# Start-up order of the ScalarE stream with an early activation warm-up, narrower output pieces, and small clean-ups of group tests

A Trainium2 kernel in raw Bass, reviewed for correctness before it was run.

## The reference

~~~python
import jax, jax.numpy as jnp
from jax import lax
import numpy as np
D_MODEL = 4096
BATCH = 1
SEQ = 256
DEPTH = 1
MEM_LEN = 256
HEAD_DIM = 128
DIL_GROUPS = ((128, 1), (512, 4), (2048, 16))
ATTN_WIDTH = 3 * D_MODEL // 8
CONV_WIDTH = 3 * D_MODEL // 8
XATTN_WIDTH = D_MODEL // 4
MIX_WIDTH = ATTN_WIDTH + CONV_WIDTH + XATTN_WIDTH
N_ATTN_HEADS = ATTN_WIDTH // HEAD_DIM
HEADS_PER_DIL = N_ATTN_HEADS // len(DIL_GROUPS)
N_XATTN_HEADS = 4
XATTN_HEAD_DIM = XATTN_WIDTH // N_XATTN_HEADS
CONV_K = 3
IN_COLS = 4 * ATTN_WIDTH + 4 * CONV_WIDTH + 2 * XATTN_WIDTH
BLOCK = 128
ROPE_THETA = 10000.0
EPS = 1e-6
NEG_INF = -1e30
kernel_name = "hybrid_dilated_conv_memory_layer"
def rms_norm(x, g):
    x32 = x.astype(jnp.float32)
    y = x32 * lax.rsqrt(jnp.mean(x32 * x32, axis=-1, keepdims=True) + EPS)
    return (y * g.astype(jnp.float32)).astype(x.dtype)
def rope(x, pos):
    half = x.shape[-1] // 2
    inv = 1.0 / (ROPE_THETA ** (jnp.arange(half, dtype=jnp.float32) / half))
    ang = pos.astype(jnp.float32)[:, None] * inv[None, :]
    cos = jnp.cos(ang)[:, None, :]
    sin = jnp.sin(ang)[:, None, :]
    x32 = x.astype(jnp.float32)
    x1, x2 = x32[..., :half], x32[..., half:]
    return jnp.concatenate([x1 * cos - x2 * sin, x2 * cos + x1 * sin], axis=-1).astype(x.dtype)
def dilated_window_attention(q, k, v, window, dilation):
    b, s, h, dh = q.shape
    steps = window // dilation
    L = s // dilation
    nb = -(-L // BLOCK)
    Lp = nb * BLOCK
    bd = b * dilation
    def to_sub(t):
        t = t.reshape(b, L, dilation, h, dh).transpose(0, 2, 1, 3, 4).reshape(bd, L, h, dh)
        return jnp.pad(t, ((0, 0), (0, Lp - L), (0, 0), (0, 0)))
    def band(t):
        tp = jnp.pad(t, ((0, 0), (BLOCK, 0), (0, 0), (0, 0))).reshape(bd, nb + 1, BLOCK, h, dh)
        return jnp.concatenate([tp[:, :-1], tp[:, 1:]], axis=2)
    qb = to_sub(q).reshape(bd, nb, BLOCK, h, dh)
    kb = band(to_sub(k))
    vb = band(to_sub(v))
    scores = jnp.einsum('znqhd,znkhd->znhqk', qb, kb,
                        preferred_element_type=jnp.float32) * (dh ** -0.5)
    qi = jnp.arange(BLOCK)[:, None]
    kk = jnp.arange(2 * BLOCK)[None, :]
    dist = qi + BLOCK - kk
    key_pos = (jnp.arange(nb)[:, None, None] - 1) * BLOCK + kk[None]
    valid = (dist >= 0) & (dist <= steps) & (key_pos >= 0)
    scores = jnp.where(valid[None, :, None], scores, NEG_INF)
    lse = jax.nn.logsumexp(scores, axis=-1)
    p = jnp.exp(scores - lse[..., None])
    out = jnp.einsum('znhqk,znkhd->znqhd', p.astype(v.dtype), vb)
    out = out.reshape(b, dilation, Lp, h, dh)[:, :, :L].transpose(0, 2, 1, 3, 4).reshape(b, s, h, dh)
    lse = lse.transpose(0, 1, 3, 2).reshape(b, dilation, Lp, h)[:, :, :L]
    lse = lse.transpose(0, 2, 1, 3).reshape(b, s, h)
    return out, lse
def short_conv(u, w):
    s = u.shape[1]
    up = jnp.pad(u, ((0, 0), (CONV_K - 1, 0), (0, 0)))
    y = up[:, 0:s] * w[0]
    for j in range(1, CONV_K):
        y = y + up[:, j:j + s] * w[j]
    return y
def memory_cross_attention(q, mk, mv):
    scores = jnp.einsum('bshd,bmhd->bhsm', q, mk,
                        preferred_element_type=jnp.float32) * (q.shape[-1] ** -0.5)
    p = jax.nn.softmax(scores, axis=-1)
    return jnp.einsum('bhsm,bmhd->bshd', p.astype(mv.dtype), mv)
def setup_inputs(seed: int = 0) -> dict:
    key = jax.random.key(seed)
    ks = jax.random.split(key, 10)
    f32 = jnp.float32
    x = jax.random.normal(ks[0], (BATCH, SEQ, D_MODEL), f32)
    mem = jax.random.normal(ks[1], (BATCH, MEM_LEN, D_MODEL), f32)
    pre_norm = 1.0 + 0.05 * jax.random.normal(ks[2], (DEPTH, D_MODEL), f32)
    w_in = jax.random.normal(ks[3], (DEPTH, D_MODEL, IN_COLS), f32) * D_MODEL ** -0.5
    conv_w = jax.random.normal(ks[4], (DEPTH, CONV_K, CONV_WIDTH), f32) * CONV_K ** -0.5
    mem_norm = 1.0 + 0.05 * jax.random.normal(ks[5], (DEPTH, D_MODEL), f32)
    w_mem_kv = jax.random.normal(ks[6], (DEPTH, D_MODEL, 2 * XATTN_WIDTH), f32) * D_MODEL ** -0.5
    w_out = jax.random.normal(ks[7], (DEPTH, MIX_WIDTH, D_MODEL), f32) * MIX_WIDTH ** -0.5
    post_norm = 1.0 + 0.05 * jax.random.normal(ks[8], (DEPTH, D_MODEL), f32)
    return {"x": x, "mem": mem, "pre_norm": pre_norm, "w_in": w_in, "conv_w": conv_w,
            "mem_norm": mem_norm, "w_mem_kv": w_mem_kv, "w_out": w_out,
            "post_norm": post_norm}
def reference(x, mem, pre_norm, w_in, conv_w, mem_norm, w_mem_kv, w_out, post_norm):
    b, s, _ = x.shape
    m_len = mem.shape[1]
    pos = jnp.arange(s)
    mem_pos = jnp.arange(m_len)
    sizes = (ATTN_WIDTH,) * 4 + (CONV_WIDTH,) * 4 + (XATTN_WIDTH,) * 2
    split_pts = [int(c) for c in np.cumsum(sizes)[:-1]]
    for layer in range(DEPTH):
        h = rms_norm(x, pre_norm[layer])
        proj = h @ w_in[layer]
        q_a, k_a, v_a, z_a, u_c, b_c, c_c, z_c, q_x, z_x = jnp.split(proj, split_pts, axis=-1)
        q_a = rope(q_a.reshape(b, s, N_ATTN_HEADS, HEAD_DIM), pos)
        k_a = rope(k_a.reshape(b, s, N_ATTN_HEADS, HEAD_DIM), pos)
        v_a = v_a.reshape(b, s, N_ATTN_HEADS, HEAD_DIM)
        outs, lses = [], []
        for g, (window, dil) in enumerate(DIL_GROUPS):
            sl = slice(g * HEADS_PER_DIL, (g + 1) * HEADS_PER_DIL)
            o, l = dilated_window_attention(q_a[:, :, sl], k_a[:, :, sl], v_a[:, :, sl], window, dil)
            outs.append(o)
            lses.append(l)
        o = jnp.stack(outs, axis=2)
        alpha = jax.nn.softmax(jnp.stack(lses, axis=2), axis=2)
        y_attn = (o * alpha[..., None].astype(o.dtype)).reshape(b, s, ATTN_WIDTH)
        y_attn = y_attn * jax.nn.silu(z_a)
        y_conv = b_c * short_conv(c_c * u_c, conv_w[layer]) * jax.nn.silu(z_c)
        mkv = rms_norm(mem, mem_norm[layer]) @ w_mem_kv[layer]
        mk, mv = jnp.split(mkv, 2, axis=-1)
        mk = rope(mk.reshape(b, m_len, N_XATTN_HEADS, XATTN_HEAD_DIM), mem_pos)
        mv = mv.reshape(b, m_len, N_XATTN_HEADS, XATTN_HEAD_DIM)
        qx = rope(q_x.reshape(b, s, N_XATTN_HEADS, XATTN_HEAD_DIM), pos + m_len)
        y_x = memory_cross_attention(qx, mk, mv).reshape(b, s, XATTN_WIDTH) * jax.nn.silu(z_x)
        y = jnp.concatenate([y_attn, y_conv, y_x], axis=-1) @ w_out[layer]
        x = x + rms_norm(y, post_norm[layer])
    return x
_drawn_inputs = setup_inputs
def setup_inputs(seed=0):
    import zlib
    import numpy as np
    out = dict(_drawn_inputs(seed))
    spreads = {}
    factors = {'mem_norm': 8.0}
    for name, (base, spread) in spreads.items():
        noise = np.random.default_rng([zlib.crc32(name.encode()), seed]).standard_normal(out[name].shape)
        drawn = base * np.exp(spread * noise) if base else spread * noise
        out[name] = __import__('jax').numpy.asarray(drawn.astype(out[name].dtype))
    for name, factor in factors.items():
        out[name] = (out[name] * factor).astype(out[name].dtype)
    return out
~~~

## The kernel before

This version passed the check below.

Parts that the change does not touch are left out, as marked.

~~~python
import concourse.bass as bass
from concourse import mybir
from contextlib import ExitStack
F32 = mybir.dt.float32
F32R = mybir.dt.float32r
ALU = mybir.AluOpType
ACT = mybir.ActivationFunctionType
AX_X = mybir.AxisListType.X
P = 128
D = 4096
HALVES = 2
TOK = 256
KT = D // P
COLS = 512
RING = 4
CH = 16
PIECES = D // COLS
ATTN_W = CONV_W = 3 * D // 8
X_W = D // 4
HEAD = 128
XHEAD = 256
DILS = 3
HPG = COLS // HEAD
XPG = COLS // XHEAD
KEYS = P + TOK
TAPS = 3
EPS = 1e-6
SCALE = float(HEAD) ** -0.5
XSCALE = float(XHEAD) ** -0.5
LOWEST = -3.0e38
G_MEM, G_X, G_ATTN, G_CONV, G_OUT, G_END = 0, 4, 8, 20, 32, 40
COL_X = 4 * ATTN_W + 4 * CONV_W
OUT_ORDER = [(j + 12) % CH for j in range(CH)]
IN_ORDER = list(range(CH))
Y_CONV, Y_X = ATTN_W // P, (ATTN_W + CONV_W) // P
OUT_COLS = 1024
OUT_PIECES = D // OUT_COLS
PE_CUT = 8
EW_CUT = 12
V_PRE, V_MEM, V_CONV = 0, KT, 2 * KT
N_VEC = 2 * KT + TAPS * CONV_W // P
def hybrid_layer(nc, x, mem, pre_norm, w_in, conv_w, mem_norm, w_mem_kv, w_out, post_norm,
                 ident_in, rope_local, rope_q, rope_mem, masks, out):
    x_t = x.rearrange("a (h p) d -> p (a h) d", p=P)
    mem_t = mem.rearrange("a (h p) d -> p (a h) d", p=P)
    out_t = out.rearrange("a (h p) d -> p (a h) d", p=P)
    w_in_t = w_in.rearrange("a (c t p) n -> p (a c) t n", t=2, p=P)
    w_mem_t = w_mem_kv.rearrange("a (c t p) n -> p (a c) t n", t=2, p=P)
    w_out_t = w_out.rearrange("a (c t p) n -> p (a c) t n", t=2, p=P)
    with ExitStack() as ctx:
        KB = 1024
        base = -(-nc.sbuf_base // 64) * 64
        def at(name, kb, shape, dt=F32):
            return nc.alloc_sbuf_tensor_at(name, shape, dt, offset=base + int(kb * KB))
        x_hi = at("x_hi", 0, [P, KT, TOK], F32R)
        x_lo = at("x_lo", 32, [P, KT, TOK], F32R)
        y_norm = at("y_norm", 0, [P, HALVES, D])
        x_res = at("x_res", 32, [P, HALVES, D])
        y_hi = at("y_hi", 64, [P, KT, TOK], F32R)
        y_lo = at("y_lo", 96, [P, KT, TOK], F32R)
# ... lines 61 to 72 left out
        sig = at("sig", 116, [P, HALVES, COLS])
        raw = at("raw", 128, [P, RING, 2, COLS])
        w_hi = at("w_hi", 144, [P, RING, 2, COLS], F32R)
        w_lo = at("w_lo", 160, [P, RING, 2, COLS], F32R)
        mk_t = at("mk_t", 176, [P, 2 * 4, TOK])
        mv_s = at("mv_s", 184, [P, HALVES, 2, COLS])
        att = at("att", 176, [P, DILS, HALVES, COLS])
        conv_p = at("conv_p", 188, [P, HALVES, COLS])
        piece = at("piece", 188, [P, 2, HALVES, COLS])
        conv_y = at("conv_y", 192, [P, 4, TOK])
        rot = at("rot", 196, [P, HALVES, COLS])
        b_s = at("b_s", 196, [P, HALVES, COLS])
        rot2 = at("rot2", 200, [P, COLS])
        g_post = at("g_post", 176, [P, D])
        ident = at("ident", 202, [P, P])
        vecs = at("vecs", 202.5, [P, N_VEC])
        cs_mem = at("cs_mem", 203, [P, 2, HALVES, XHEAD // 2])
        vec_rows = at("vec_rows", 205, [N_VEC, P])
        st = at("st", 207, [P, 192])
        squares = at("squares", 205, [P, HALVES, COLS], mybir.dt.bfloat16)
        mem_sq, x_sq, y_sq = (st[:, o:o + 16].rearrange("p (h c) -> p h c", h=2) for o in (0, 16, 32))
        row_sum, row_ms, row_rms = st[:, 48:50], st[:, 50:52], st[:, 52:54]
        mem_rstd, x_rstd, y_rstd = (st[:, o:o + 2] for o in (54, 56, 58))
        row_max, neg_max, row_exp, row_inv = (st[:, o:o + 8] for o in (64, 72, 80, 88))
        all_neg, all_sum, all_w = (st[:, o:o + 24].rearrange("p (g r) -> p g r", g=DILS)
                                   for o in (96, 120, 144))
        min_neg, den, den2 = (st[:, o:o + 8] for o in (168, 176, 184))
        acc = ctx.enter_context(nc.psum_tensor("acc", [P, 2, HALVES, COLS], F32))
        work = ctx.enter_context(nc.psum_tensor("work", [P, 4, COLS], F32))
        def sem(name):
            return ctx.enter_context(nc.semaphore(name))
        raw_landed = [sem(f"raw_landed{s}") for s in range(RING)]
        slot_seen = sem("slot_seen")
        hi_ready, lo_ready, chunks_used = sem("hi_ready"), sem("lo_ready"), sem("chunks_used")
        acc_free = [sem("acc_free0"), sem("acc_free1")]
        vecs_landed = sem("vecs_landed")
        const_landed, mem_tab_landed, tab_landed = sem("const_landed"), sem("mem_tab_landed"), sem("tab_landed")
        mask_landed, post_landed = sem("mask_landed"), sem("post_landed")
        vecs_turned, vecs_ready = sem("vecs_turned"), sem("vecs_ready")
        first_landed = [sem("first_landed0"), sem("first_landed1")]
        piece_landed = [sem("piece_landed0"), sem("piece_landed1")]
        piece_turned, piece_hi, piece_lo = sem("piece_turned"), sem("piece_hi"), sem("piece_lo")
        rms_step, rstd_ready = sem("rms_step"), sem("rstd_ready")
        rot_step, rot_ready, turned, turned_copied = (
            sem("rot_step"), sem("rot_ready"), sem("turned"), sem("turned_copied"))
        max_ready, sum_kept = sem("max_ready"), sem("sum_kept")
        scored, masked, neg_ready, exp_ready = sem("scored"), sem("masked"), sem("neg_ready"), sem("exp_ready")
        inv_ready = sem("inv_ready")
        probs_turned, probs_copied, mixed = sem("probs_turned"), sem("probs_copied"), sem("mixed")
        sig_ready, gated = sem("sig_ready"), sem("gated")
        fin_turned, fin_hi, fin_lo = sem("fin_turned"), sem("fin_hi"), sem("fin_lo")
        fac_min = sem("fac_min")
        fac_step, fac_exp, fac_ready, att_scaled = (
            sem("fac_step"), sem("fac_exp"), sem("fac_ready"), sem("att_scaled"))
        p_turned, tap2_ready, tap1_ready, conv_ready, y_mul = (
            sem("p_turned"), sem("tap2_ready"), sem("tap1_ready"), sem("conv_ready"), sem("y_mul"))
        tile_done = sem("tile_done")
        sq_ready, y_ready, out_ready, out_landed = (
            sem("sq_ready"), sem("y_ready"), sem("out_ready"), sem("out_landed"))
        def chunk_no(n, j):
            return n * CH + j
        def group_done(n):
            return n * CH + CH
        def piece_slot(m):
            return 1 - m % 2 if m < PIECES else 1
        def piece_wait(eng, m):
            if m < 2:
                eng.wait_ge(first_landed[m], 16)
            else:
                loads = m // 2 if m < PIECES else PIECES // 2 + (m - PIECES)
                eng.wait_ge(piece_landed[piece_slot(m)], 16 * loads)
        def piece_source(m):
            source = mem_t if m < PIECES else x_t
            return source[:, :, m % PIECES * COLS:(m % PIECES + 1) * COLS]
        def halves_out(n, par, halves):
            return n + (2 - par + halves)
        block = ctx.enter_context(nc.Block())
        @block.sync
        def _(sp):
            sp.dma_start(ident[:], ident_in).then_inc(const_landed, 16)
            for m in range(2):
                sp.dma_start(piece[:, piece_slot(m)], piece_source(m)).then_inc(first_landed[m], 16)
                sp.dma_start(raw[:, m], w_mem_t[:, m, :, 0:COLS]).then_inc(raw_landed[m], 16)
            for j in range(2, CH):
                if j >= RING:
                    sp.wait_ge(lo_ready, j - (RING - 1))
                sp.dma_start(raw[:, j % RING], w_mem_t[:, j, :, 0:COLS]).then_inc(raw_landed[j % RING], 16)
            def load_group(n, weights, col, order):
                for j in range(CH):
                    s = j % RING
                    sp.wait_ge(lo_ready, chunk_no(n, j) - (RING - 1))
                    sp.sem_inc(slot_seen, 1)
                    sp.dma_start(raw[:, s], weights[:, order[j], :, bass.ds(col, COLS)]
                                 ).then_inc(raw_landed[s], 16)
            for n, col in ((1, X_W), (2, COLS), (3, X_W + COLS)):
                load_group(n, w_mem_t, col, IN_ORDER)
            with sp.Fori(0, 2) as i:
                load_group(i * 2 + G_X, w_in_t, i * COLS + COL_X, IN_ORDER)
                load_group(i * 2 + (G_X + 1), w_in_t, i * COLS + (COL_X + X_W), IN_ORDER)
            with sp.Fori(0, DILS) as i:
                for part in range(4):
                    load_group(i * 4 + (G_ATTN + part), w_in_t, i * COLS + part * ATTN_W, IN_ORDER)
            with sp.Fori(0, 3) as i:
                for step, part in enumerate((0, 2, 1, 3)):
                    load_group(i * 4 + (G_CONV + step), w_in_t,
                               i * COLS + (4 * ATTN_W + part * CONV_W), IN_ORDER)
            with sp.Fori(0, 8) as i:
                load_group(i + G_OUT, w_out_t, i * COLS, OUT_ORDER)
            pieces = 0
            for h in range(HALVES):
                for q in range(OUT_PIECES):
                    pieces += 1
                    sp.wait_ge(out_ready, pieces)
                    sp.dma_start(out_t[:, h, q * OUT_COLS:(q + 1) * OUT_COLS],
                                 y_norm[:, h, q * OUT_COLS:(q + 1) * OUT_COLS]).then_inc(out_landed, 16)
            sp.wait_ge(out_landed, 16 * pieces)
        @block.gpsimd
        def _(pool_q):
            pool_q.dma_start(cs_mem[:], rope_mem).then_inc(mem_tab_landed, 16)
            for m in range(2, 2 * PIECES):
                pool_q.wait_ge(piece_lo, m - 1 if m <= PIECES else m)
                s = piece_slot(m)
                pool_q.dma_start(piece[:, s], piece_source(m)).then_inc(piece_landed[s], 16)
            pool_q.wait_ge(chunks_used, group_done(G_X - 1))
            pool_q.dma_start(cs_q[:], rope_q).then_inc(tab_landed, 16)
            pool_q.dma_start(cs_local[:], rope_local).then_inc(tab_landed, 16)
            pool_q.dma_start(mask[:], masks[0]).then_inc(mask_landed, 16)
            for g in range(1, DILS):
                pool_q.wait_ge(masked, 4 * g)
                pool_q.dma_start(mask[:], masks[g]).then_inc(mask_landed, 16)
            pool_q.wait_ge(chunks_used, group_done(G_OUT - 1))
            pool_q.dma_start(x_res[:], x_t).then_inc(post_landed, 16)
            pool_q.wait_ge(fin_lo, 16)
            pool_q.dma_start(g_post[:], post_norm.partition_broadcast(P)).then_inc(post_landed, 16)
        @block.tensor
        def _(pe):
            def turn_piece(src, banks, done):
                for t in range(4):
                    for h in range(HALVES):
                        last = nc.tensor.transpose(
                            work[:, banks[t // 2], (t % 2) * TOK + h * P:(t % 2) * TOK + (h + 1) * P],
                            src[:, h, t * P:(t + 1) * P], ident[:])
                last.then_inc(done, 1)
            def chunks(n, par, first, last, hi, lo, order=IN_ORDER):
                for j in range(first, last):
                    s = j % RING
                    if j == 0:
                        pe.wait_ge(acc_free[par], halves_out(n, par, 0))
                    if order is OUT_ORDER and j == CH - 2:
                        pe.wait_ge(fin_lo, 16)
                    if n is G_MEM and j % 2 == 0:
                        pe.wait_ge(piece_lo, j // 2 + 1)
                    product(chunk_no(n, j), s, j, order[j], par, hi, lo)
            def product(c, s, j, rows, par, hi, lo, halves=range(HALVES), used=True):
                pe.wait_ge(hi_ready, c + 1)
                pe.wait_ge(lo_ready, c + 1)
                for t in range(2):
                    k = 2 * rows + t
                    for h in halves:
                        into, tok = acc[:, par, h], slice(h * P, (h + 1) * P)
                        start, stop = j == 0 and t == 0, j == CH - 1 and t == 1
                        nc.tensor.matmul(into, hi[:, k, tok], w_hi[:, s, t], start=start, stop=False)
                        nc.tensor.matmul(into, hi[:, k, tok], w_lo[:, s, t], start=False, stop=False)
                        mm = nc.tensor.matmul(into, lo[:, k, tok], w_hi[:, s, t], start=False, stop=stop)
                if used:
                    mm.then_inc(chunks_used, 1)
                return mm
            def turn_mem(m):
                piece_wait(pe, m)
                if 2 <= m < PIECES:
                    pe.wait_ge(piece_lo, m - 1)
                elif m > PIECES:
                    pe.wait_ge(piece_lo, m)
                turn_piece(piece[:, piece_slot(m)], (0, 1) if m < PIECES and m % 2 == 0 else (2, 3), piece_turned)
            def turn_x(m):
                turn_mem(PIECES + m)
# ... lines 249 to 257 left out
            nc.tensor.transpose(work[:, 2, 0:N_VEC], vec_rows[:], ident[0:N_VEC, 0:N_VEC]).then_inc(vecs_turned, 1)
            pe.wait_ge(vecs_ready, 1)
            for m in range(1, PIECES):
                turn_mem(m)
# ... lines 262 to 288 left out
            with pe.Fori(0, 2) as i:
# ... lines 290 to 295 left out
                for hd in range(XPG):
                    for q in range(HALVES):
                        for d in range(2):
                            mm = nc.tensor.matmul(
                                work[:, 2 + hd, q * TOK:(q + 1) * TOK],
                                q_t[:, 2 * hd + d, q * P:(q + 1) * P],
                                mk_t[:, bass.ds(i * 4 + (2 * hd + d), 1), :].rearrange("p a b -> p (a b)"),
                                start=(d == 0), stop=(d == 1))
                    mm.then_inc(scored, 1)
                chunks(n, 1, 6, 8, x_hi, x_lo)
                for hd in range(XPG):
# ... lines 307 to 316 left out
                for q in range(HALVES):
                    for hd in range(XPG):
                        for kk in range(HALVES):
                            mm = nc.tensor.matmul(
                                work[:, 2 + q, hd * XHEAD:(hd + 1) * XHEAD],
                                xprobs_t[:, hd, kk, q * P:(q + 1) * P],
                                mv_s[:, kk, bass.ds(i, 1), hd * XHEAD:(hd + 1) * XHEAD]
                                .rearrange("p a b -> p (a b)"),
                                start=(kk == 0), stop=(kk == 1))
                    mm.then_inc(mixed, 1)
                chunks(n, 1, 10, CH, x_hi, x_lo)
                n = i * 2 + (G_X + 2)
# ... lines 329 to 331 left out
            with pe.Fori(0, DILS) as i:
# ... lines 333 to 345 left out
                                     start=True, stop=True).then_inc(scored, 1)
                chunks(n + 2, 0, 6, 11, x_hi, x_lo)
                for hd in range(HPG):
                    pe.wait_ge(exp_ready, i * 8 + (2 * hd + 10))
                    nc.tensor.transpose(work[:, hd, 0:P], probs[:, hd, 0:P], ident[:])
                    for kk in range(2):
                        tr = nc.tensor.transpose(work[:, hd, (kk + 1) * P:(kk + 2) * P],
                                                 probs[:, hd, (kk + 1) * P:(kk + 2) * P], ident[:])
                    tr.then_inc(probs_turned, 1)
                chunks(n + 2, 0, 11, CH, x_hi, x_lo)
                chunks(n + 3, 1, 0, 5, x_hi, x_lo)
                pe.wait_ge(probs_copied, i * 4 + 8)
                pe.wait_ge(acc_free[0], halves_out(n + 2, 0, 2))
                for hd in range(HPG):
                    nc.tensor.matmul(work[:, 0, hd * HEAD:(hd + 1) * HEAD], probs_t[:, hd, 0:P],
                                     v_s[:, 0, hd * HEAD:(hd + 1) * HEAD],
                                     start=True, stop=True)
                mm = None
                for hd in range(HPG):
                    for kk in range(2):
                        mm = nc.tensor.matmul(work[:, 1, hd * HEAD:(hd + 1) * HEAD],
                                              probs_t[:, hd, (kk + 1) * P:(kk + 2) * P],
                                              v_s[:, kk, hd * HEAD:(hd + 1) * HEAD],
                                              start=(kk == 0), stop=(kk == 1))
                mm.then_inc(mixed, 1)
                chunks(n + 3, 1, 5, CH, x_hi, x_lo)
                chunks(n + 4, 0, 0, PE_CUT, x_hi, x_lo)
            def convolution(i, hi, lo, order):
                n = i * 4 + G_CONV
                chunks(n, 0, PE_CUT, CH, x_hi, x_lo)
                chunks(n + 1, 1, 0, 6, x_hi, x_lo)
                pe.wait_ge(att_scaled, i * 2 + 2)
                turn_piece(att_y, (0, 1), fin_turned)
                chunks(n + 1, 1, 6, CH, x_hi, x_lo)
                chunks(n + 2, 0, 0, 4, x_hi, x_lo)
# ... lines 381 to 391 left out
                n = i * 2 + G_OUT
                chunks(n, 0, PE_CUT, CH, y_hi, y_lo, OUT_ORDER)
                chunks(n + 1, 1, 0, CH, y_hi, y_lo, OUT_ORDER)
                chunks(n + 2, 0, 0, PE_CUT, y_hi, y_lo, OUT_ORDER)
            chunks(G_END - 2, 0, PE_CUT, CH, y_hi, y_lo, OUT_ORDER)
            last = G_END - 1
            chunks(last, 1, 0, CH - RING, y_hi, y_lo, OUT_ORDER)
            for h in range(HALVES):
                for j in range(CH - RING, CH):
                    mm = product(chunk_no(last, j), j % RING, j, OUT_ORDER[j], 1, y_hi, y_lo, halves=[h], used=False)
                mm.then_inc(tile_done, 1)
        @block.scalar
        def _(act):
            def hi(n, first, last):
                for j in range(first, last):
                    s = j % RING
                    act.wait_ge(raw_landed[s], n * (16 * CH // RING) + 16 * (j // RING + 1))
                    if n is not G_MEM or j >= RING:
                        act.wait_ge(chunks_used, chunk_no(n, j) - (RING - 1))
                    nc.scalar.activation(w_hi[:, s], raw[:, s], ACT.Copy).then_inc(hi_ready, 1)
            def square_piece(m, src, sq):
                for h in range(HALVES):
                    nc.scalar.activation(squares[:, h], src[:, h], ACT.Square, accum_out=sq[:, h, m:m + 1])
            def split_piece(dst_hi, banks, gain, tile, done):
                for t in range(4):
                    last = nc.scalar.activation(
                        dst_hi[:, bass.ds(tile + t, 1), :].rearrange("p a b -> p (a b)"),
                        work[:, banks[t // 2], (t % 2) * TOK:(t % 2 + 1) * TOK], ACT.Copy,
                        scale=vecs[:, bass.ds(tile + (gain + t), 1)])
                last.then_inc(done, 1)
            def split_mem(m):
                piece_wait(act, m)
                if m > 0:
                    act.wait_ge(piece_hi, m)
                square_piece(m % PIECES, piece[:, piece_slot(m)], mem_sq if m < PIECES else x_sq)
                act.wait_ge(piece_turned, m + 1)
                if m < PIECES:
                    split_piece(y_hi, (0, 1) if m % 2 == 0 else (2, 3), V_MEM, 4 * m, piece_hi)
                else:
                    split_piece(x_hi, (2, 3), V_PRE, 4 * (m - PIECES), piece_hi)
            def split_x(m):
                split_mem(PIECES + m)
            def copy_turned(r, banks, dst):
                act.wait_ge(turned, r + 1)
                for b in range(2):
                    nc.scalar.activation(dst[:, 2 * b:2 * b + 2], work[:, banks[b]].rearrange("p (a b) -> p a b", a=2),
                                         ACT.Copy).then_inc(turned_copied, 1)
            def evacuate(n, par, dst, rstd):
                act.wait_ge(chunks_used, group_done(n))
                for h in range(HALVES):
                    nc.scalar.activation(dst[h], acc[:, par, h], ACT.Copy, scale=rstd[:, h:h + 1]
                                         ).then_inc(acc_free[par], 1)
            def sigmoids(n, par):
                act.wait_ge(chunks_used, group_done(n))
                for h in range(HALVES):
                    nc.scalar.activation(sig[:, h], acc[:, par, h], ACT.Sigmoid, scale=x_rstd[:, h:h + 1]
                                         ).then_inc(sig_ready, 1)
            def final_hi(f, kt, banks):
                act.wait_ge(fin_turned, f + 1)
                for b in range(2):
                    nc.scalar.activation(y_hi[:, bass.ds(kt + 2 * b, 2), :],
                                         work[:, banks[b]].rearrange("p (a b) -> p a b", a=2),
                                         ACT.Copy).then_inc(fin_hi, 1)
            for first, rows in ((V_MEM, mem_norm.rearrange("a (k p) -> (a k) p", p=P)),
                                (V_PRE, pre_norm.rearrange("a (k p) -> (a k) p", p=P)),
                                (V_CONV, conv_w.rearrange("a t (k p) -> (a t k) p", p=P))):
                act.dma_start(vec_rows[first:first + rows.shape[0], :], rows).then_inc(vecs_landed, 16)
            for par in range(2):
                act.sem_inc(acc_free[par], 2)
            act.wait_ge(vecs_ready, 1)
            split_mem(0)
            hi(G_MEM, 0, 2)
            for m in range(1, PIECES):
                hi(G_MEM, 2 * m, 2 * m + 1)
                split_mem(m)
                hi(G_MEM, 2 * m + 1, 2 * m + 2)
            hi(1, 0, 1)
            act.wait_ge(rms_step, 2)
            nc.scalar.activation(row_rms, row_ms, ACT.Sqrt).then_inc(rms_step, 1)
            hi(1, 1, 6)
            split_x(0)
            hi(1, 6, 8)
            copy_turned(0, (0, 1), mk_t[:, 0:4])
            hi(1, 8, 11)
            split_x(1)
            hi(1, 11, 15)
            split_x(2)
# ... lines 479 to 499 left out
            act.wait_ge(rms_step, 5)
            nc.scalar.activation(row_rms, row_ms, ACT.Sqrt).then_inc(rms_step, 1)
            hi(G_X, 5, EW_CUT)
            act.wait_ge(rstd_ready, 2)
            with act.Fori(0, 2) as i:
# ... lines 505 to 517 left out
                for hd in range(XPG):
                    act.wait_ge(probs_turned, i * 2 + (hd + 1))
                    nc.scalar.activation(xprobs_t[:, hd], work[:, hd].rearrange("p (a b) -> p a b", a=2),
                                         ACT.Copy).then_inc(probs_copied, 1)
                hi(n + 1, 12, CH)
                hi(n + 2, 0, 4)
# ... lines 524 to 527 left out
            with act.Fori(0, DILS) as i:
# ... lines 529 to 537 left out
                for hd in range(HPG):
                    for q in range(HALVES):
                        r, keys = q * HPG + hd, slice(q * P, P + q * TOK)
                        nc.scalar.activation(probs[:, hd, keys], probs[:, hd, keys], ACT.Exp,
                                             bias=neg_max[:, r:r + 1], scale=SCALE,
# ... lines 543 to 546 left out
                for hd in range(HPG):
                    act.wait_ge(probs_turned, i * 4 + (hd + 5))
                    nc.scalar.activation(probs_t[:, hd], work[:, hd, 0:KEYS], ACT.Copy
                                         ).then_inc(probs_copied, 1)
                hi(n + 2, 15, CH)
                hi(n + 3, 0, 4)
                evacuate(n + 2, 0, [v_s[:, h] for h in range(2)], x_rstd)
                hi(n + 3, 4, CH)
                hi(n + 4, 0, 4)
# ... lines 556 to 559 left out
            with act.Fori(0, 3) as i:
                n = i * 4 + G_CONV
                hi(n, EW_CUT, CH)
                hi(n + 1, 0, 4)
                evacuate(n, 0, [conv_p[:, h] for h in range(2)], x_rstd)
                hi(n + 1, 4, 10)
                final_hi(i * 2 + 2, i * 4, (0, 1))
# ... lines 567 to 569 left out
                for t in range(4):
                    nc.scalar.activation(conv_y[:, t], work[:, t // 2, (t % 2) * TOK:(t % 2 + 1) * TOK], ACT.Copy,
                                         scale=vecs[:, bass.ds(i * 4 + (V_CONV + 2 * (CONV_W // P) + t), 1)]
                                         ).then_inc(tap2_ready, 1)
                hi(n + 2, 8, CH)
                hi(n + 3, 0, 4)
                evacuate(n + 2, 0, [b_s[:, h] for h in range(2)], x_rstd)
                hi(n + 3, 4, CH)
                hi(n + 4, 0, 4)
                sigmoids(n + 3, 1)
                hi(n + 4, 4, 10)
                for b in range(2):
                    act.wait_ge(y_mul, i * 2 + (b + 1))
                    nc.scalar.activation(y_hi[:, bass.ds(i * 4 + (Y_CONV + 2 * b), 2), :],
                                         conv_y[:, 2 * b:2 * b + 2], ACT.Copy).then_inc(fin_hi, 1)
                hi(n + 4, 10, EW_CUT)
            def square_rows(n, par, g):
                act.wait_ge(chunks_used, group_done(n))
                for h in range(HALVES):
                    nc.scalar.activation(squares[:, h], acc[:, par, h], ACT.Square,
                                         accum_out=y_sq[:, h, bass.ds(g, 1)]).then_inc(sq_ready, 1)
            with act.Fori(0, 3) as i:
                n = i * 2 + G_OUT
                hi(n, EW_CUT, CH)
                hi(n + 1, 0, 4)
                square_rows(n, 0, i * 2)
                hi(n + 1, 4, CH)
                hi(n + 2, 0, 4)
                square_rows(n + 1, 1, i * 2 + 1)
                hi(n + 2, 4, EW_CUT)
            hi(G_END - 2, EW_CUT, CH)
            hi(G_END - 1, 0, 4)
            square_rows(G_END - 2, 0, 6)
            hi(G_END - 1, 4, CH)
            nc.scalar.activation(row_rms, x_rstd, ACT.Sqrt)
            for h in range(HALVES):
                act.wait_ge(tile_done, h + 1)
                nc.scalar.activation(squares[:, h], acc[:, 1, h], ACT.Square,
                                     accum_out=y_sq[:, h, 7:8]).then_inc(sq_ready, 1)
                act.wait_ge(rms_step, 8 + 3 * h)
                nc.scalar.activation(row_rms[:, h:h + 1], row_ms[:, h:h + 1], ACT.Sqrt).then_inc(rms_step, 1)
        @block.vector
        def _(dve):
            V = nc.vector
            def lo(n, first, last):
                for j in range(first, last):
                    s = j % RING
                    dve.wait_ge(hi_ready, chunk_no(n, j) + 1)
                    V.tensor_tensor(w_lo[:, s], raw[:, s], w_hi[:, s].bitcast(F32), ALU.subtract
                                    ).then_inc(lo_ready, 1)
            def split_piece(dst_hi, dst_lo, banks, gain, tile, done):
                for t in range(4):
# ... lines 622 to 634 left out
            def split_x(m):
                split_mem(PIECES + m)
            def mean_square(sq, step, halves=slice(0, HALVES)):
                V.tensor_reduce(row_sum[:, halves], sq[:, halves], AX_X, ALU.add).then_inc(rms_step, 1)
                dve.wait_ge(rms_step, step + 1)
                V.tensor_scalar(row_ms[:, halves], row_sum[:, halves], 1.0 / D, EPS, ALU.mult, ALU.add
                                ).then_inc(rms_step, 1)
            def rstd_of(rstd, step, halves=slice(0, HALVES)):
                dve.wait_ge(rms_step, step + 3)
                V.reciprocal(rstd[:, halves], row_rms[:, halves]).then_inc(rstd_ready, 1)
            def rotate(n, par, h, rr, cs, heads, half):
                rstd = (mem_rstd if cs is cs_mem else x_rstd)[:, h:h + 1]
                a = acc[:, par, h].rearrange("p (g s d) -> p g s d", g=heads, s=2)
                o = rot[:, h].rearrange("p (g s d) -> p g s d", g=heads, s=2)
# ... lines 649 to 659 left out
                                       ).then_inc(acc_free[par], 1)
                dve.wait_ge(rot_step, rr * 2 + 2)
                V.tensor_tensor(o[:, :, 0], o[:, :, 0], r2[:, 0], ALU.subtract).then_inc(rot_ready, 1)
                dve.wait_ge(acc_free[par], halves_out(n, par, h + 1))
                V.tensor_tensor(o[:, :, 1], o[:, :, 1], r2[:, 1], ALU.add).then_inc(rot_ready, 1)
            def gate(zi, n, par):
                for h in range(HALVES):
                    dve.wait_ge(sig_ready, zi * 2 + (h + 1))
                    V.scalar_tensor_tensor(sig[:, h], acc[:, par, h], x_rstd[:, h:h + 1], sig[:, h],
                                           ALU.mult, ALU.mult).then_inc(acc_free[par], 1)
            def final_lo(f, kt, banks):
                for b in range(2):
                    dve.wait_ge(fin_hi, f * 2 + (b + 1))
                    V.tensor_tensor(y_lo[:, bass.ds(kt + 2 * b, 2), :],
                                    work[:, banks[b]].rearrange("p (a b) -> p a b", a=2),
                                    y_hi[:, bass.ds(kt + 2 * b, 2), :].bitcast(F32), ALU.subtract
                                    ).then_inc(fin_lo, 1)
            dve.wait_ge(vecs_turned, 1)
            V.tensor_copy(vecs[:], work[:, 2, 0:N_VEC]).then_inc(vecs_ready, 1)
            dve.wait_ge(vecs_ready, 1)
            split_mem(0)
            lo(G_MEM, 0, 2)
            for m in range(1, PIECES):
                lo(G_MEM, 2 * m, 2 * m + 1)
                split_mem(m)
                lo(G_MEM, 2 * m + 1, 2 * m + 2)
            mean_square(mem_sq, 0)
            lo(1, 0, 3)
            rstd_of(mem_rstd, 0)
            lo(1, 3, 4)
            dve.wait_ge(mem_tab_landed, 16)
            dve.wait_ge(rstd_ready, 1)
            rotate(0, 0, 0, 0, cs_mem, XPG, XHEAD // 2)
            lo(1, 4, 5)
            rotate(0, 0, 1, 1, cs_mem, XPG, XHEAD // 2)
# ... lines 695 to 719 left out
            lo(G_X, 4, 6)
            rstd_of(x_rstd, 3)
            dve.wait_ge(rstd_ready, 2)
            lo(G_X, 6, EW_CUT)
            dve.wait_ge(tab_landed, 32)
            with dve.Fori(0, 2) as i:
# ... lines 726 to 732 left out
                for hd in range(XPG):
# ... lines 734 to 738 left out
                    V.tensor_scalar(neg_max[:, 0:4].rearrange("p (q g) -> p g q", g=2)[:, hd],
                                    row_max[:, 2 * hd:2 * hd + 2], -XSCALE, None, ALU.mult
                                    ).then_inc(neg_ready, 1)
                lo(n + 1, 10, 13)
# ... lines 743 to 761 left out
            with dve.Fori(0, DILS) as i:
# ... lines 763 to 784 left out
                dve.wait_ge(max_ready, i * 2 + 6)
                V.tensor_scalar(neg_max[:], row_max[:], -SCALE, None, ALU.mult).then_inc(neg_ready, 1)
                V.tensor_scalar(all_neg[:, bass.ds(i, 1)].rearrange("p a b -> p (a b)"), row_max[:], -SCALE, None,
                                ALU.mult).then_inc(fac_step, 1)
                lo(n + 2, 11, CH)
# ... lines 790 to 829 left out
            with dve.Fori(0, 3) as i:
# ... lines 831 to 844 left out
                for h in range(HALVES):
                    V.scalar_tensor_tensor(conv_p[:, h], acc[:, 1, h], x_rstd[:, h:h + 1], conv_p[:, h],
                                           ALU.mult, ALU.mult).then_inc(acc_free[1], 1)
                lo(n + 2, 4, 8)
# ... lines 849 to 878 left out
            def gain_rows(n, par, g):
                for h in range(HALVES):
                    dve.wait_ge(sq_ready, g * 2 + (h + 1))
                    V.tensor_tensor(y_norm[:, h, bass.ds(g * COLS, COLS)], acc[:, par, h],
                                    g_post[:, bass.ds(g * COLS, COLS)], ALU.mult).then_inc(acc_free[par], 1)
            with dve.Fori(0, 3) as i:
# ... lines 885 to 888 left out
                gain_rows(n, 0, i * 2)
                lo(n + 1, 6, CH)
                lo(n + 2, 0, 6)
                gain_rows(n + 1, 1, i * 2 + 1)
                lo(n + 2, 6, EW_CUT)
            lo(G_END - 2, EW_CUT, CH)
            lo(G_END - 1, 0, 6)
            gain_rows(G_END - 2, 0, 6)
            lo(G_END - 1, 6, CH)
            for h in range(HALVES):
                dve.wait_ge(sq_ready, 15 + h)
                mean_square(y_sq, 6 + 3 * h, slice(h, h + 1))
                V.tensor_tensor(y_norm[:, h, D - COLS:D], acc[:, 1, h], g_post[:, D - COLS:D], ALU.mult
                                ).then_inc(acc_free[1], 1)
                rstd_of(y_rstd, 6 + 3 * h, slice(h, h + 1))
                dve.wait_ge(acc_free[1], halves_out(G_END - 1, 1, h + 1))
                dve.wait_ge(rstd_ready, 3 + h)
                for q in range(OUT_PIECES):
                    piece = (slice(None), h, slice(q * OUT_COLS, (q + 1) * OUT_COLS))
                    V.scalar_tensor_tensor(y_norm[piece], y_norm[piece], y_rstd[:, h:h + 1], x_res[piece],
                                           ALU.mult, ALU.add).then_inc(out_ready, 1)
_INS = ['x', 'mem', 'pre_norm', 'w_in', 'conv_w', 'mem_norm', 'w_mem_kv', 'w_out', 'post_norm']
def _rope_table(first, dim):
    import numpy as np
    half = dim // 2
    inv = (np.float32(1.0) / (np.float32(10000.0) ** (np.arange(half, dtype=np.float32) / np.float32(half))))
    ang = (np.arange(first, first + TOK, dtype=np.float32)[:, None] * inv[None, :].astype(np.float32))
    both = np.stack([np.cos(ang), np.sin(ang)]).astype(np.float32)
    return np.ascontiguousarray(both.reshape(2, HALVES, P, half).transpose(2, 0, 1, 3))
def _mask_table():
    import numpy as np
    out = np.empty((DILS, P, KEYS), np.float32)
    for g, (window, dil) in enumerate(((128, 1), (512, 4), (2048, 16))):
        dist = np.arange(TOK)[:, None] - np.arange(TOK)[None, :]
        seen = (dist >= 0) & (dist <= window) & (dist % dil == 0)
        full = np.where(seen, np.float32(0), np.float32(-1e30))
        out[g, :, :P] = full[:P, :P]
        out[g, :, P:] = full[P:]
    return out
def kernel(**inputs):
    import numpy as _np
# ... lines 930 to 940 left out
    for name, a in [(n, inputs[n]) for n in _INS] + list(consts.items()):
        a = _np.ascontiguousarray(a)
        arrays[f"in_{name}_dram"] = a
        args.append(nc.dram_tensor(f"in_{name}_dram", a.shape, mybir.dt.from_np(a.dtype), kind="ExternalInput").ap())
    args.append(nc.dram_tensor("out_0_dram", (1, TOK, D), F32, kind="ExternalOutput").ap())
    hybrid_layer(nc, *args)
    r = _run(nc, [arrays], core_ids=[0])
    return r.results[0]["out_0_dram"]
~~~

## The change

The change lets ScalarE begin earlier: the wait for the transposed gain vectors moves from the head of its stream to the first place where a gain is applied, so the squares of the first memory piece overlap the vector preparation. A small `ones` tile, set by VectorE, feeds a warm-up activation at the start and the square-root warm-up before the tail. The final normalisation and store work in 512-column pieces instead of 1024, so that stores start sooner. The identity tests against `G_MEM` become an explicit `first_group(n)`, and a redundant initialisation and a shadowed name are removed.

~~~diff
--- before.py
+++ after.py
@@ -32,10 +32,8 @@
 COL_X = 4 * ATTN_W + 4 * CONV_W
 OUT_ORDER = [(j + 12) % CH for j in range(CH)]
 IN_ORDER = list(range(CH))
 Y_CONV, Y_X = ATTN_W // P, (ATTN_W + CONV_W) // P
-OUT_COLS = 1024
-OUT_PIECES = D // OUT_COLS
 PE_CUT = 8
 EW_CUT = 12
 V_PRE, V_MEM, V_CONV = 0, KT, 2 * KT
 N_VEC = 2 * KT + TAPS * CONV_W // P
@@ -92,8 +90,9 @@
         squares = at("squares", 205, [P, HALVES, COLS], mybir.dt.bfloat16)
         mem_sq, x_sq, y_sq = (st[:, o:o + 16].rearrange("p (h c) -> p h c", h=2) for o in (0, 16, 32))
         row_sum, row_ms, row_rms = st[:, 48:50], st[:, 50:52], st[:, 52:54]
         mem_rstd, x_rstd, y_rstd = (st[:, o:o + 2] for o in (54, 56, 58))
+        ones = st[:, 60:62]
         row_max, neg_max, row_exp, row_inv = (st[:, o:o + 8] for o in (64, 72, 80, 88))
         all_neg, all_sum, all_w = (st[:, o:o + 24].rearrange("p (g r) -> p g r", g=DILS)
                                    for o in (96, 120, 144))
         min_neg, den, den2 = (st[:, o:o + 8] for o in (168, 176, 184))
@@ -104,8 +103,9 @@
         raw_landed = [sem(f"raw_landed{s}") for s in range(RING)]
         slot_seen = sem("slot_seen")
         hi_ready, lo_ready, chunks_used = sem("hi_ready"), sem("lo_ready"), sem("chunks_used")
         acc_free = [sem("acc_free0"), sem("acc_free1")]
+        ones_ready = sem("ones_ready")
         vecs_landed = sem("vecs_landed")
         const_landed, mem_tab_landed, tab_landed = sem("const_landed"), sem("mem_tab_landed"), sem("tab_landed")
         mask_landed, post_landed = sem("mask_landed"), sem("post_landed")
         vecs_turned, vecs_ready = sem("vecs_turned"), sem("vecs_ready")
@@ -130,8 +130,10 @@
         sq_ready, y_ready, out_ready, out_landed = (
             sem("sq_ready"), sem("y_ready"), sem("out_ready"), sem("out_landed"))
         def chunk_no(n, j):
             return n * CH + j
+        def first_group(n):
+            return isinstance(n, int) and n == G_MEM
         def group_done(n):
             return n * CH + CH
         def piece_slot(m):
             return 1 - m % 2 if m < PIECES else 1
@@ -179,13 +181,13 @@
             with sp.Fori(0, 8) as i:
                 load_group(i + G_OUT, w_out_t, i * COLS, OUT_ORDER)
             pieces = 0
             for h in range(HALVES):
-                for q in range(OUT_PIECES):
+                for col in range(0, D, COLS):
                     pieces += 1
                     sp.wait_ge(out_ready, pieces)
-                    sp.dma_start(out_t[:, h, q * OUT_COLS:(q + 1) * OUT_COLS],
-                                 y_norm[:, h, q * OUT_COLS:(q + 1) * OUT_COLS]).then_inc(out_landed, 16)
+                    sp.dma_start(out_t[:, h, col:col + COLS], y_norm[:, h, col:col + COLS]
+                                 ).then_inc(out_landed, 16)
             sp.wait_ge(out_landed, 16 * pieces)
         @block.gpsimd
         def _(pool_q):
             pool_q.dma_start(cs_mem[:], rope_mem).then_inc(mem_tab_landed, 16)
@@ -219,9 +221,9 @@
                     if j == 0:
                         pe.wait_ge(acc_free[par], halves_out(n, par, 0))
                     if order is OUT_ORDER and j == CH - 2:
                         pe.wait_ge(fin_lo, 16)
-                    if n is G_MEM and j % 2 == 0:
+                    if first_group(n) and j % 2 == 0:
                         pe.wait_ge(piece_lo, j // 2 + 1)
                     product(chunk_no(n, j), s, j, order[j], par, hi, lo)
             def product(c, s, j, rows, par, hi, lo, halves=range(HALVES), used=True):
                 pe.wait_ge(hi_ready, c + 1)
@@ -359,9 +361,8 @@
                 for hd in range(HPG):
                     nc.tensor.matmul(work[:, 0, hd * HEAD:(hd + 1) * HEAD], probs_t[:, hd, 0:P],
                                      v_s[:, 0, hd * HEAD:(hd + 1) * HEAD],
                                      start=True, stop=True)
-                mm = None
                 for hd in range(HPG):
                     for kk in range(2):
                         mm = nc.tensor.matmul(work[:, 1, hd * HEAD:(hd + 1) * HEAD],
                                               probs_t[:, hd, (kk + 1) * P:(kk + 2) * P],
@@ -405,9 +406,9 @@
             def hi(n, first, last):
                 for j in range(first, last):
                     s = j % RING
                     act.wait_ge(raw_landed[s], n * (16 * CH // RING) + 16 * (j // RING + 1))
-                    if n is not G_MEM or j >= RING:
+                    if not first_group(n) or j >= RING:
                         act.wait_ge(chunks_used, chunk_no(n, j) - (RING - 1))
                     nc.scalar.activation(w_hi[:, s], raw[:, s], ACT.Copy).then_inc(hi_ready, 1)
             def square_piece(m, src, sq):
                 for h in range(HALVES):
@@ -424,8 +425,10 @@
                 if m > 0:
                     act.wait_ge(piece_hi, m)
                 square_piece(m % PIECES, piece[:, piece_slot(m)], mem_sq if m < PIECES else x_sq)
                 act.wait_ge(piece_turned, m + 1)
+                if m == 0:
+                    act.wait_ge(vecs_ready, 1)
                 if m < PIECES:
                     split_piece(y_hi, (0, 1) if m % 2 == 0 else (2, 3), V_MEM, 4 * m, piece_hi)
                 else:
                     split_piece(x_hi, (2, 3), V_PRE, 4 * (m - PIECES), piece_hi)
@@ -457,9 +460,10 @@
                                 (V_CONV, conv_w.rearrange("a t (k p) -> (a t k) p", p=P))):
                 act.dma_start(vec_rows[first:first + rows.shape[0], :], rows).then_inc(vecs_landed, 16)
             for par in range(2):
                 act.sem_inc(acc_free[par], 2)
-            act.wait_ge(vecs_ready, 1)
+            act.wait_ge(ones_ready, 1)
+            nc.scalar.activation(ones[:, 1:2], ones[:, 0:1], ACT.Copy)
             split_mem(0)
             hi(G_MEM, 0, 2)
             for m in range(1, PIECES):
                 hi(G_MEM, 2 * m, 2 * m + 1)
@@ -600,9 +604,9 @@
             hi(G_END - 2, EW_CUT, CH)
             hi(G_END - 1, 0, 4)
             square_rows(G_END - 2, 0, 6)
             hi(G_END - 1, 4, CH)
-            nc.scalar.activation(row_rms, x_rstd, ACT.Sqrt)
+            nc.scalar.activation(row_rms, ones, ACT.Sqrt)
             for h in range(HALVES):
                 act.wait_ge(tile_done, h + 1)
                 nc.scalar.activation(squares[:, h], acc[:, 1, h], ACT.Square,
                                      accum_out=y_sq[:, h, 7:8]).then_inc(sq_ready, 1)
@@ -673,8 +677,9 @@
                     V.tensor_tensor(y_lo[:, bass.ds(kt + 2 * b, 2), :],
                                     work[:, banks[b]].rearrange("p (a b) -> p a b", a=2),
                                     y_hi[:, bass.ds(kt + 2 * b, 2), :].bitcast(F32), ALU.subtract
                                     ).then_inc(fin_lo, 1)
+            V.memset(ones[:], 1.0).then_inc(ones_ready, 1)
             dve.wait_ge(vecs_turned, 1)
             V.tensor_copy(vecs[:], work[:, 2, 0:N_VEC]).then_inc(vecs_ready, 1)
             dve.wait_ge(vecs_ready, 1)
             split_mem(0)
@@ -902,11 +907,11 @@
                                 ).then_inc(acc_free[1], 1)
                 rstd_of(y_rstd, 6 + 3 * h, slice(h, h + 1))
                 dve.wait_ge(acc_free[1], halves_out(G_END - 1, 1, h + 1))
                 dve.wait_ge(rstd_ready, 3 + h)
-                for q in range(OUT_PIECES):
-                    piece = (slice(None), h, slice(q * OUT_COLS, (q + 1) * OUT_COLS))
-                    V.scalar_tensor_tensor(y_norm[piece], y_norm[piece], y_rstd[:, h:h + 1], x_res[piece],
+                for col in range(0, D, COLS):
+                    part = (slice(None), h, slice(col, col + COLS))
+                    V.scalar_tensor_tensor(y_norm[part], y_norm[part], y_rstd[:, h:h + 1], x_res[part],
                                            ALU.mult, ALU.add).then_inc(out_ready, 1)
 _INS = ['x', 'mem', 'pre_norm', 'w_in', 'conv_w', 'mem_norm', 'w_mem_kv', 'w_out', 'post_norm']
 def _rope_table(first, dim):
     import numpy as np
~~~

## The check

The check is the build for the chip, then a run in the instruction-level simulator with its race detector on. The run must end, and the outputs must be finite and agree with the reference within bounds. The ways it can end:

A. it passes
B. a data race: two accesses to the same memory (SBUF, PSUM or DRAM) that nothing orders, a PSUM bank conflict among them
C. a semaphore race: a wait that different increments can meet, or an increment or clear that is not ordered with a wait and can change what the wait sees
D. deadlock or hang: instructions wait on each other for ever, whether the build finds the cycle, the simulator stops, or the run times out
E. NaN or inf turns up in an output or on the way
F. wrong values: finite, but they differ from the reference by more than the check allows
G. a read of memory that was never written or still holds another tile's data, or an access out of bounds
H. the build refuses the kernel: no space, an operand or instruction that the hardware rules do not allow, or a check of the builder such as low-precision accumulation
I. the chip stops the program with an error

## The review, before the run

**Moved wait on `vecs_ready` (least trusted).** Before the change, ScalarE ran `act.wait_ge(vecs_ready, 1)` ahead of `split_mem(0)`. Now the wait sits inside `split_mem`, after `square_piece(...)` and after `act.wait_ge(piece_turned, m + 1)`. The gain operand `vecs[...]` is still covered, because `split_piece` comes after the wait. The question is what else the old wait protected.

`square_piece` writes `squares[:, h]`. The layout has `squares = at("squares", 205, [P, HALVES, COLS], bfloat16)`, which is 2·512·2 = 2048 bytes, from 205 to 207 KB. It also has `vec_rows = at("vec_rows", 205, [N_VEC, P])`. `N_VEC` is 64 + 36 = 100 and a row is 512 bytes, from 205 to 205.5 KB on partitions 0 to 99. The two share an address: the first 256 bf16 elements of `squares[:, 0]` are exactly `vec_rows`.

Who touches those bytes at the start:
- Three DMAs from the ScalarE queue write `vec_rows` and signal `vecs_landed`.
- TensorE reads it in `nc.tensor.transpose(work[:, 2, 0:N_VEC], vec_rows[:], ...)`, which signals `vecs_turned`.
- ScalarE writes `squares[:, 0]` in `square_piece(0)`.

The old chain was DMA → transpose → `vecs_turned` → VectorE copy → `vecs_ready` → ScalarE, so the squares came after the last read. In the new order ScalarE passes only two waits before the write. One is `ones_ready`, which VectorE raises from a memset placed before its own `dve.wait_ge(vecs_turned, 1)`. The other is `first_landed[0]` through `piece_wait`, raised by a DMA on the sync queue. Neither follows from the `vec_rows` loads or the transpose.

Issuing the loads from ScalarE's own queue orders nothing either. The Trainium skill's DMA page says that only a full completion count shows the data has landed. The waits on `piece_turned` and `vecs_ready` both come after the write. For m = 0 the `piece_hi` wait is skipped.

So the Square output is unordered with the DMA writes and with the transpose read. If the Square lands between load and read, `vecs` gets bit patterns of squares as gains and conv taps. Even if timing is kind, a detector that follows semaphore order sees the conflict. Later pieces are safe: from m = 1 on, the `piece_hi` wait follows a split that waited for `vecs_ready`.

**`ones`.** Columns 60:62 of `st` lie between `y_rstd` (58:60) and `row_max` (64:72), so nothing else uses them. The memset is ordered before the warm-up by `ones_ready`, one increment against one wait. The warm-up writes column 1 from column 0. The late Sqrt reads both after many ScalarE waits on work completed later on the same engine. Its result in `row_rms` is discarded, as before.

**Output pieces.** VectorE increments `out_ready` 8 times per half, 16 in all. Sync waits for 1 to 16 in the same half and column order, then for `out_landed` at 16·16. The slices tile 4096 columns exactly and each store follows its own increment. Safe.

**`first_group(n)`.** Plain integers give the same answer as `n is G_MEM`. Loop expressions fail `isinstance` and take the general path, as before. Safe.

**Removed `mm = None`.** The loops always assign `mm` before `mm.then_inc(mixed, 1)`. Safe.

**Renamed `part`.** VectorE's local no longer shadows the `piece` tensor. Safe.

**Counts and deadlock.** The moved wait depends on sync, TensorE and VectorE work that needs nothing from ScalarE's squares. `vecs_ready` is still incremented once. No cycle appears.

**Numerics.** The tail arithmetic is unchanged per element. Bad values could come only from the overlap above.

Chances: A 4%, B 90%, C 1%, D 1%, E 1%, F 2%, G 0.5%, H 0.5%, I 0%.

Forecast: B

## The result

The version failed with a data race.

~~~text
RaceCondition: Single-core race (core 0)
WRITE(squares_86) without proper synchronization with prior op WRITE(vec_rows_84) that updates vecs_landed to 16, but this WRITE only waited on vecs_landed >= 0. The prior op is SDMA packets on HWDGE queue of Activation (qActDynamicHW) engines 0,1,2,3,4,5,6,7,8,9,10,11,12,13,14,15 (#0 on engine 0).
Prior Instruction I-7884 : ACT DMACopy out=[dt.float32@vec_rows_84_set+4096:[[128, 32], [1, 128]]] in=[dt.float32@in_mem_norm_dram_set:[[128, 32], [1, 128]]] queue=qActDynamicHW mode=Copy oob_is_err=True cce_op=AluOpType.bypass single_packet=False ant_dge_precooked=True  update:S[vecs_landed]+=16
Current Instruction I-7892 : ACT Activation wait:S[first_landed0]>=16 out=[dt.bfloat16@squares_86_set:[[1024, 128], [1, 512]], dt.float32@st_85_set:[[192, 128], [1, 1]]] in=[dt.float32@piece_75_set+1024:[[2048, 128], [1, 512]], 0, 1, 0] func=ActivationFunctionType.Square 
~~~

## The repair

A later version passed the same check. Against the failing version:

~~~diff
--- before.py
+++ after.py
@@ -420,20 +420,18 @@
                         work[:, banks[t // 2], (t % 2) * TOK:(t % 2 + 1) * TOK], ACT.Copy,
                         scale=vecs[:, bass.ds(tile + (gain + t), 1)])
                 last.then_inc(done, 1)
             def split_mem(m):
                 piece_wait(act, m)
                 if m > 0:
                     act.wait_ge(piece_hi, m)
                 square_piece(m % PIECES, piece[:, piece_slot(m)], mem_sq if m < PIECES else x_sq)
                 act.wait_ge(piece_turned, m + 1)
-                if m == 0:
-                    act.wait_ge(vecs_ready, 1)
                 if m < PIECES:
                     split_piece(y_hi, (0, 1) if m % 2 == 0 else (2, 3), V_MEM, 4 * m, piece_hi)
                 else:
                     split_piece(x_hi, (2, 3), V_PRE, 4 * (m - PIECES), piece_hi)
             def split_x(m):
                 split_mem(PIECES + m)
             def copy_turned(r, banks, dst):
                 act.wait_ge(turned, r + 1)
                 for b in range(2):
@@ -457,18 +455,19 @@
                                          ACT.Copy).then_inc(fin_hi, 1)
             for first, rows in ((V_MEM, mem_norm.rearrange("a (k p) -> (a k) p", p=P)),
                                 (V_PRE, pre_norm.rearrange("a (k p) -> (a k) p", p=P)),
                                 (V_CONV, conv_w.rearrange("a t (k p) -> (a t k) p", p=P))):
                 act.dma_start(vec_rows[first:first + rows.shape[0], :], rows).then_inc(vecs_landed, 16)
             for par in range(2):
                 act.sem_inc(acc_free[par], 2)
             act.wait_ge(ones_ready, 1)
             nc.scalar.activation(ones[:, 1:2], ones[:, 0:1], ACT.Copy)
+            act.wait_ge(vecs_ready, 1)
             split_mem(0)
             hi(G_MEM, 0, 2)
             for m in range(1, PIECES):
                 hi(G_MEM, 2 * m, 2 * m + 1)
                 split_mem(m)
                 hi(G_MEM, 2 * m + 1, 2 * m + 2)
             hi(1, 0, 1)
             act.wait_ge(rms_step, 2)
             nc.scalar.activation(row_rms, row_ms, ACT.Sqrt).then_inc(rms_step, 1)
~~~

## Which parts matter

Each of these was run through the same check:

- only the part of the repair at lines 429 to 430 (from `if m == 0:`) of the failing version: failed with a data race, as before
- only the part of the repair at lines 466 to 466 (from `split_mem(0)`) of the failing version: passed the check

## Why

**The shared bytes.** Two tensors start at the same address:

- `squares = at("squares", 205, ...)` holds two rows of 512 bf16 values, 1024 bytes each.
- `vec_rows = at("vec_rows", 205, [N_VEC, P])` holds 512 bytes on each of 100 partitions.

On partitions 0 to 99, the first 512 bytes of `squares[:, 0]` are therefore `vec_rows`. `squares[:, 1]` starts 1024 bytes further on and is clear of it.

**The order before the change.** The old `act.wait_ge(vecs_ready, 1)` stood ahead of `split_mem(0)`. VectorE raises `vecs_ready` after its wait on `vecs_turned`, and TensorE raises `vecs_turned` when the transpose of `vec_rows` completes. So the first Square came after the last read of `vec_rows`. The wait thus did two jobs: it made `vecs` ready to use as a scale, and it marked the `vec_rows` bytes as free.

**The order after the change.** The wait moved into `split_mem`, below `square_piece(...)`. That kept the first job and lost the second. Before its first Square, ScalarE now waits for only two things:

- `ones_ready`, raised by a memset that VectorE runs before it waits on `vecs_turned`;
- `first_landed[0]`, raised by a load on the sync queue.

Neither follows from the `vec_rows` loads.

**The message.** The prior instruction writes `vec_rows_84_set+4096` over 32 rows of 128. Offset 4096 is row 32, which is `V_MEM`, so this is the `mem_norm` load, the first of the three. The current instruction reads `piece_75_set+1024`. That is slot 1, half 0, and `piece_slot(0)` is 1, so it is the Square of half 0 in `split_mem(0)`. It carries `S[first_landed0]>=16` and has no path from `vecs_landed`, hence "only waited on vecs_landed >= 0". Both instructions come from ScalarE, but the load completes on the DMA engines, so issue order does not order its write.

The printed code leaves the transpose's read of `vec_rows` unordered with the same Square. The printed message names one pair and does not report that one.

**The repair.** Putting `act.wait_ge(vecs_ready, 1)` back before `split_mem(0)` is the whole cure. Alone, it passed. It restores a real completion chain ahead of the write, so it does more than silence the check.

Deleting the `if m == 0:` wait was tried alone and raced as before. It adds no ordering. Once the early wait is back, the inner one is redundant, because `vecs_ready` has already reached 1.

The `ones` tile and its warm-up, the 512-column pieces, `first_group` and the other clean-ups play no part. They all stay in the version that passed, and the warm-up still runs ahead of the restored wait.

**Not settled.** TensorE's own wait on `vecs_landed` is not in the printed lines; the passing runs are consistent with one. Giving `squares` an address away from `vec_rows` for the first piece would also remove the overlap and keep the earlier start, but this was not run and may not find room. What the failing version would have computed without the detector is not shown.

## On a chip

Harm is possible: if the Square lands after any of the loads and before the transpose reads `vec_rows`, pairs of bf16 squares become gains or conv taps. If it lands wholly before all three loads or wholly after the read, nothing is lost. This rests on the code's addresses and on the DMA page of the Trainium skill, by which only the full completion count shows that data has landed; no chip run is shown, and the actual timing is open.

## The review in hindsight

The review was right in letter and in cause. The deciding step was the question what else the moved wait had protected, answered from the layout: "The two share an address: the first 256 bf16 elements of `squares[:, 0]` are exactly `vec_rows`." It then listed the waits left ahead of the Square and traced each to its source. The tool's pair, the load into `vec_rows` against the first Square, is one of the two conflicts it named.

It also dealt with the tempting excuse that ScalarE issues both the loads and the Square, and it closed the later pieces through the `piece_hi` wait, so the fault was pinned to m = 0.

One small flaw: it gave the old chain as "DMA → transpose" without saying that TensorE's wait on `vecs_landed` lies in lines left out. In the printed material that link rests on the earlier version having passed.

## What to carry to other kernels

When a wait is moved later, list every write and read between its old and new place, and check each against everything the wait ordered, not only the operand whose name the semaphore bears. Where tensors are placed by hand, compute the byte ranges: a scratch output that nobody reads can still overwrite another tensor's live bytes. A DMA issued from an engine's own queue is not ordered by that with the engine's later compute instructions; a wait that follows from its full completion count orders them.
